# A change to a kernel

A Trainium2 kernel in Tile for eight cores. Each change is traced through the code before it is run; then its result is given, and at the end why.

## The inputs

From the reference program:

~~~python
D_MODEL = 2048
BATCH = 1
SEQ = 512
DEPTH = 1
GRID_W = 64
CTX_LEN = 256
CHUNK = 128
ROWS_PER_CHUNK = CHUNK // GRID_W
MIX_W = D_MODEL
A_WIDTH = MIX_W // 2
A_HEADS = 8
A_HEAD_DIM = A_WIDTH // A_HEADS
B_WIDTH = MIX_W - A_WIDTH
B_HEADS = 4
B_DV = B_WIDTH // B_HEADS
B_DK = B_DV // 2
B_KEY_W = B_HEADS * B_DK
GATE_RANK = 16
GATE_TAU = 16.0
FFN_HIDDEN = -(-8 * D_MODEL // (3 * 256)) * 256
P_IN = 2 * A_WIDTH + 2 * B_KEY_W + 2 * B_WIDTH + 2 * GATE_RANK
EPS = 1e-6
kernel_name = 'hybrid_gmlp_gla_prefix_dit'
_drawn_inputs = setup_float32
def setup_float32(seed: int = 0) -> dict:
    key = jax.random.key(0)
    ks = iter(jax.random.split(key, 32))
    f32 = jnp.float32
    def nrm(shape, scale=1.0):
        return jax.random.normal(next(ks), shape, f32) * scale
    def gain(shape):
        return 1.0 + nrm(shape, 0.05)
    L = DEPTH
    return {
        'x': nrm((BATCH, SEQ, D_MODEL)),
        'c': nrm((BATCH, D_MODEL)),
        'ctx': nrm((BATCH, CTX_LEN, D_MODEL)),
        'c_ctx': nrm((D_MODEL,)),
        'w_mod': nrm((L, D_MODEL, 6 * D_MODEL), 0.5 * D_MODEL ** -0.5),
        'b_mod': nrm((L, 6 * D_MODEL), 0.01),
        'g_pre_mix': gain((L, D_MODEL)),
        'g_post_mix': gain((L, D_MODEL)),
        'g_pre_ffn': gain((L, D_MODEL)),
        'g_post_ffn': gain((L, D_MODEL)),
        'w_in': nrm((L, D_MODEL, P_IN), D_MODEL ** -0.5),
        'gmlp_ln_g': gain((L, A_WIDTH)),
        'gmlp_ln_b': nrm((L, A_WIDTH), 0.01),
        'gmlp_ws': nrm((L, A_HEADS, CHUNK, CHUNK), CHUNK ** -0.5),
        'gmlp_bs': gain((L, A_HEADS, CHUNK)),
        'gla_wd2_fwd': nrm((L, GATE_RANK, B_KEY_W), GATE_RANK ** -0.5),
        'gla_bd_fwd': nrm((L, B_KEY_W), 0.1),
        'gla_wd2_bwd': nrm((L, GATE_RANK, B_KEY_W), GATE_RANK ** -0.5),
        'gla_bd_bwd': nrm((L, B_KEY_W), 0.1),
        'gla_out_g': gain((L, B_WIDTH)),
        'w_out': nrm((L, MIX_W, D_MODEL), MIX_W ** -0.5),
        'w_ffn_in': nrm((L, D_MODEL, 2 * FFN_HIDDEN), D_MODEL ** -0.5),
        'w_ffn_out': nrm((L, FFN_HIDDEN, D_MODEL), FFN_HIDDEN ** -0.5),
    }
def setup_float32(seed=0):
    import zlib
    import numpy as np
    out = dict(_drawn_inputs(seed))
    spreads = {}
    factors = {'ctx': 2.773,
     'c_ctx': 4.233,
     'b_mod': 3.519,
     'g_post_mix': 3.499,
     'g_pre_ffn': 2.853,
     'g_post_ffn': 3.79,
     'gmlp_ln_g': 6.208,
     'gmlp_ln_b': 64.0,
     'gmlp_bs': 6.447,
     'gla_wd2_fwd': 3.473,
     'gla_bd_fwd': 8.0,
     'gla_wd2_bwd': 2.837,
     'gla_bd_bwd': 8.0,
     'gla_out_g': 6.951}
    for name, (base, spread) in spreads.items():
        noise = np.random.default_rng([zlib.crc32(name.encode()), seed]).standard_normal(out[name].shape)
        drawn = base * np.exp(spread * noise) if base else spread * noise
        out[name] = __import__('jax').numpy.asarray(drawn.astype(out[name].dtype))
    for name, factor in factors.items():
        out[name] = (out[name] * factor).astype(out[name].dtype)
    return out
def setup_inputs():
    return {k: jnp.asarray(v).astype(jnp.bfloat16) for k, v in setup_float32(0).items()}
~~~

## The kernel

This version passes the check below. Parts that the changes do not touch are left out, as marked.

~~~python
import contextlib
import numpy as np
import concourse.bass as bass
from concourse import mybir
from concourse.libnrt import PhysicalAddress, get_dma_mask_from_physical, logical_to_physical_core_id
BF = mybir.dt.bfloat16
F32 = mybir.dt.float32
AF = mybir.ActivationFunctionType
OP = mybir.AluOpType
ORDERED = {mybir.EngineType.Activation, mybir.EngineType.SP, mybir.EngineType.Pool, mybir.EngineType.PE, mybir.EngineType.DVE}
RG = [list(range(8))]
D = 2048
KT = 16
EPS = 1e-6
CLAMP = 38.0
HID = 704
DBG = {}
def input_shard_spec():
    return {"w_ffn_out": (None, None, ("core_a", "core_b", "hbm"))}
def _decay_tables():
    t = np.arange(128)
    tabs = np.zeros((128, 2, 640), np.float32)
    for d in range(2):
        def span(lo, hi):
            return ((t >= lo) & (t < hi)).astype(np.float32)
# ... lines 26 to 60 left out
C_ID, C_REP, C_TAB = 0, 128, 256
C_TOT = C_TAB + 1280
C_MF = C_TOT + 2
C_W = C_MF + 256
class Mem:
    def __init__(self, pool):
        self.pool, self.n = pool, 0
    def at(self, off, shape, dt, name):
        return self.pool.tile(list(shape), dt, name=name, tag=name, offset=off)
def kernel(tc, ins, outs):
# ... lines 71 to 81 left out
    dma = nc.sync.dma_start
    with tc.sbuf_pool(name="small", bufs=1) as sm, tc.sbuf_pool(name="big", bufs=1) as bigp, \
            tc.psum_pool(name="psum", bufs=8) as pp, contextlib.ExitStack() as order:
        order.enter_context(tc.manual_schedule(engines=ORDERED))
        def ps(shape, dt=F32):
            return pp.tile(list(shape), dt, name="ps", tag="ps")
        def t(shape, dt, name, bufs=None):
            if bufs:
                return sm.tile(list(shape), dt, name=name, tag=name, bufs=bufs)
            return sm.tile(list(shape), dt, name=name, tag=name)
        big = Mem(bigp)
        mm = nc.tensor.matmul
# ... lines 94 to 100 left out
        wm2 = big.at(R4, [128, 3, KT, 256], BF, "wm2")
# ... lines 102 to 105 left out
        PCS = ((0, 4), (4, 8), (8, 12), (12, 14), (14, 16))
# ... lines 107 to 112 left out
        WA = [big.at(R1 + 6144 + 1024 * w, [128, KT, 32], BF, "WA%d" % w) for w in range(2)]
# ... lines 114 to 123 left out
        W_D, W_K, W_VV, W_V = 0, 32, 160, 288
        def ldw(dst0, n, src, parts=1):
            kn = KT // parts
            for p in range(parts):
                dma(out=win[:, kn * p:kn * p + kn, dst0:dst0 + n], in_=wi[0, 128 * kn * p:128 * kn * (p + 1), src].rearrange("(k p) c -> p k c", p=128))
        def ldm(kh, m):
            dma(out=wm1[kh][m][:], in_=wmod[0, 1024 * kh:1024 * kh + 1024, bass.ds(pid * 256 + 2048 * m, 256)].rearrange("(k p) c -> p k c", p=128))
# ... lines 131 to 135 left out
        dma(out=xown[0:64, :], in_=xd[0, bass.ds(pid * 64, 64), :])
        dma(out=xown[64:96, :], in_=cd[0, bass.ds(pid * 32, 32), :])
        ldm(0, 0)
        ldm(0, 1)
        dma(out=rowb[0:2, :], in_=bmod[0, 0:4096].rearrange("(m c) -> m c", c=2048)[:, bass.ds(pid * 256, 256)])
        dma(out=rowb[2:3, :], in_=ins["g_pre_mix"][:, bass.ds(pid * 256, 256)])
# ... lines 142 to 146 left out
        dma(out=wd2s[0:16, 0:128], in_=ins["gla_wd2_fwd"][0, :, hcol])
        dma(out=wd2s[16:32, 128:256], in_=ins["gla_wd2_bwd"][0, :, hcol])
        dma(out=wd2s[32:33, 0:128], in_=ins["gla_bd_fwd"][:, hcol])
        dma(out=wd2s[32:33, 128:256], in_=ins["gla_bd_bwd"][:, hcol])
        def ldk(q, n):
            dma(out=win[:, 4 * q:4 * q + 4 * n, W_K:W_K + 128], in_=wi[0, 512 * q:512 * q + 512 * n, bass.ds((pid // 2) * 128 + ((pid + 1) % 2) * 512 + 2048, 128)].rearrange("(k p) c -> p k c", p=128))
# ... lines 153 to 164 left out
        eps_t = t([128, 1], F32, "eps_t")
# ... lines 166 to 170 left out
        ones = ones_t[:]
# ... lines 172 to 174 left out
        def rsqrt(dst, src, n=1):
            nc.gpsimd.tensor_tensor(out=dst, in0=src, in1=half_t[0:src.shape[0], 0:n], op=OP.pow)
        c1 = tc.collective(replica_groups=RG, shared_outs=[modT[:], ssall[:], dT[0:32, :], kqT[:]] + [q[:] for q in xg], sems=9)
        cc = c1.__enter__()
# ... lines 179 to 184 left out
        ss = t([96, 2], F32, "ss")
        nc.scalar.activation(junk[:], xown[:, 0:1024], AF.Square, accum_out=ss[:, 0:1])
        nc.vector.tensor_tensor_reduce(out=junk2[:], in0=xown[:, 1024:2048], in1=xown[:, 1024:2048], scale=1.0, scalar=0.0, op0=OP.mult, op1=OP.add, accum_out=ss[:, 1:2])
        ms = t([96, 1], F32, "ms")
        nc.vector.tensor_tensor(out=ms[:], in0=ss[:, 0:1], in1=ss[:, 1:2], op=OP.add)
        rs = t([96, 1], F32, "rs")
        nc.scalar.activation(rs[:], ms[:], AF.Ln, scale=1.0 / D, bias=eps_t[0:96, :])
        nc.scalar.activation(rs[:], rs[:], AF.Exp, scale=-0.5)
        diag = t([96, 96], BF, "diag")
        nc.vector.tensor_scalar(out=diag[:], in0=ident[0:96, 0:96], scalar1=rs[:], scalar2=None, op0=OP.mult)
        qA = [big.at(R6 + 512 * d, [128, 4, 64], BF, "qA%d" % d) for d in range(2)]
        qB = [big.at(R6 + 1024 + 512 * d, [128, 4, 2, 32], BF, "qB%d" % d) for d in range(2)]
        kA = [big.at(R6 + 2048 + 1024 * d, [128, 4, 128], BF, "kA%d" % d) for d in range(2)]
        kB = [big.at(R6 + 4096 + 2048 * d, [128, 4, 2, 128], BF, "kB%d" % d) for d in range(2)]
        kD = [big.at(R6 + 8192 + 4096 * d, [128, 4, 4, 128], BF, "kD%d" % d) for d in range(2)]
        for d in range(2):
            for z in (kA, kB, kD):
                nc.gpsimd.memset(z[d][:], 0.0)
        pcr = ps([128, 32], BF)
        nc.tensor.transpose(pcr[:], rows[0:32, :], ident[0:32, 0:32])
        cs = t([128, 2, KT], BF, "cs")
        nc.scalar.activation(cs[:].rearrange("p c k -> p (c k)"), pcr[:], AF.Silu)
        lnexp()
        pwm = ps([128, 256])
        def warm(n):
            for i in range(n):
                mm(pwm[:], lhsT=ident, rhs=cst[:, 0:256], start=True, stop=True)
        xch = []
        for q in range(4):
            px = ps([128, 4, 96])
            for k in range(4):
                mm(px[:, k, :], lhsT=xown[:, 128 * (4 * q + k):128 * (4 * q + k) + 128], rhs=diag[:], start=True, stop=True)
            xch.append(px)
        nc.vector.tensor_copy(xsb[0][:], xch[0][:])
        nc.scalar.copy(xsb[1][:], xch[1][:])
# ... lines 220 to 222 left out
        def modulate(k):
# ... lines 224 to 226 left out
            for (c0, c1_, w, s0, s1) in ((0, 256, 1, 64, 96), (256, 768, 0, 0, 64)):
                dst = xT[:, k, c0:c1_].rearrange("p (r c) -> p r c", r=8)
                sc, sh = modT[:, R, 4 * h + w:4 * h + w + 1], modT[:, R, 4 * h + 2 + w:4 * h + 3 + w]
                if k in (8, 10, 11, 12, 14) and w == 1:
                    nc.gpsimd.tensor_scalar(out=dst, in0=src[:, :, s0:s1], scalar1=sc, scalar2=sh, op0=OP.mult, op1=OP.add)
                elif w == 0 or k % 4 == 3 and k < 15 or k == 9:
                    nc.vector.tensor_scalar(out=dst, in0=src[:, :, s0:s1], scalar1=sc, scalar2=sh, op0=OP.mult, op1=OP.add)
                else:
                    nc.scalar.activation(dst, src[:, :, s0:s1], AF.Identity, scale=sc, bias=sh)
        def send_x(q):
            inc = cc.remote_dma_broadcast_einops(xg[q][:].rearrange("p r k c -> p r (k c)"), xsb[q][:].rearrange("p k c -> p (k c)"), remote_sem=s_x[q], repeat="R p f -> S p R f")
            cc.wait_inc(s_x[q], inc, acquire=[xg[q][:]])
        send_x(0)
        prb = ps([128, 2, 4], BF)
# ... lines 241 to 244 left out
        NW = [[[0, 0], [0, 0]], [[0, 0], [5, 0]]]
# ... lines 246 to 258 left out
        inc = cc.remote_dma_broadcast_einops(modT[:], msend[:].rearrange("p h s c -> p (h s c)"), remote_sem=s_mod, repeat="R p f -> S p R f")
        cc.wait_inc(s_mod, inc, acquire=[modT[:]])
        send_x(1)
        nc.gpsimd.memset(win[0:1, 4, W_K:W_K + 1], 0.0)
# ... lines 263 to 287 left out
        inc = 0
        for (lo, hi, c0, c1_) in ((0, 64, 256, 768), (64, 96, 0, 256)):
            inc += cc.remote_dma_broadcast_einops(dT[0:32, c0:c1_].rearrange("p (r c) -> p r c", r=8), dsb[:, lo:hi], remote_sem=s_d, repeat="R p f -> S p R f")
        cc.wait_inc(s_d, inc, acquire=[dT[0:32, :]])
        send_x(2)
        send_x(3)
        send_x(4)
        nc.gpsimd.memset(cst[0:1, 256:257], 0.0)
        dma(out=cst[:, 256:C_W], in_=ctab[:, 256:C_W])
        def ldvv(h):
            dma(out=win[:, 8 * h:8 * h + 8, W_VV:W_VV + 128], in_=wi[0, 1024 * h:1024 * h + 1024, bass.ds(pid * 128 + 3072, 128)].rearrange("(k p) c -> p k c", p=128))
        ldvv(0)
        GOFF = R5
# ... lines 301 to 311 left out
        EC = big.at(GOFF + 27648, [128, 2, 2, 128], BF, "EC")
# ... lines 313 to 319 left out
        def kproj(ka, kb):
            for (pd, c0, c1_) in ((pkx_, 256, 768), (pkc_, 0, 256)):
                for k in range(ka, kb):
                    mm(pd[:], lhsT=win[:, k, W_K:W_K + 128], rhs=xT[:, k, c0:c1_], start=(k == 0), stop=(k == KT - 1))
        pls = [ps([128, 512]) for pr in range(3)]
        zm = big.at(R1 + 4096, [128, 512], F32, "zm")
        def la_pl(pr):
            for c in range(2):
                n = 2 * pr + c
                mm(pls[pr][:, 256 * c:256 * c + 256], lhsT=dT[:, 128 * n:128 * n + 128], rhs=wd2s[:], start=True, stop=True)
        def la_abs(pr):
            nc.scalar.activation(azs[pr][:], pls[pr][:], AF.Abs)
        def la_exp(pr):
            nc.scalar.activation(azs[pr][:], azs[pr][:], AF.Exp, scale=-1.0)
        def la_ln(pr):
            nc.scalar.activation(azs[pr][:], azs[pr][:], AF.Ln, bias=1.0)
        def la_min(pr):
            nc.vector.scalar_tensor_tensor(out=la[:, 2 * pr:2 * pr + 2, :].rearrange("p n c -> p (n c)"), in0=pls[pr][:], scalar=0.0, in1=azs[pr][:], op0=OP.min, op1=OP.subtract)
# ... lines 338 to 359 left out
        for arm in tc.SwitchCoreId([mybir.EngineType.Pool]):
            rank = arm.logical % 8
            me = arm.logical - rank
            for r in (rank ^ 1, rank):
                phys = logical_to_physical_core_id(me + r, arm.node_id_4)
                pa = PhysicalAddress.from_phys(phys, node_id=arm.node_id_4)
                cc.remote_dma(kqT[:, rank % 2, :], kq[:], remote_sem=s_kq, pid=pa.pnc, routing_id=pa.rid, dma_engine_mask=get_dma_mask_from_physical(int(arm) % 128, phys))
        cc.wait_inc(s_kq, 32, acquire=[kqT[:]])
        nc.gpsimd.memset(win[0:1, 8, W_VV:W_VV + 1], 0.0)
        ldvv(1)
        dma(out=ws[:], in_=ins["gmlp_ws"][0, bass.ds(pid, 1), :, :].rearrange("o i j -> (o i) j"))
        dma(out=lbrow[:], in_=ins["gmlp_ln_b"][:, bass.ds(pid * 128, 128)])
        dma(out=bs[:], in_=ins["gmlp_bs"][0, bass.ds(pid, 1), :])
        dma(out=psel[:], in_=pstab[bass.ds(pid, 1), :, :, :].rearrange("o a n b -> (o a) n b"))
        ldw(W_V, 128, bass.ds(pid * 128 + 1024, 128))
        dma(out=rowb2[0:4, :], in_=bmod[0, 4096:12288].rearrange("(m c) -> m c", c=2048)[:, bass.ds(pid * 256, 256)])
        for m, nm in enumerate(("g_post_mix", "g_pre_ffn", "g_post_ffn")):
            dma(out=rowb2[4 + m:5 + m, :], in_=ins[nm][:, bass.ds(pid * 256, 256)])
        dma(out=rowb2[7:8, 0:128], in_=ins["gla_out_g"][:, bass.ds(pid * 128, 128)])
        dma(out=rowb2[8:9, 0:128], in_=ins["gmlp_ln_g"][:, bass.ds(pid * 128, 128)])
        dma(out=wug[:, :, 0:128], in_=wi[0, :, bass.ds(pid * 128, 128)].rearrange("(k p) c -> p k c", p=128))
        dma(out=wug[:, :, 128:256], in_=wi[0, :, bass.ds(pid * 128 + 4096, 128)].rearrange("(k p) c -> p k c", p=128))
        dma(out=xres[:], in_=xd[0, :, bass.ds(pid * 256, 256)].rearrange("(t p) c -> p t c", p=128))
        def ldm2(m, k0, k1):
            dma(out=wm2[:, m, k0:k1, :], in_=wmod[0, 128 * k0:128 * k1, bass.ds(pid * 256 + 2048 * (m + 2), 256)].rearrange("(k p) c -> p k c", p=128))
        ldm2(0, 0, KT)
        ldm2(1, 0, KT)
        def ldwout(h):
            dma(out=wout[:, 8 * h:8 * h + 8, :], in_=ins["w_out"][0, 1024 * h:1024 * h + 1024, bass.ds(pid * 256, 256)].rearrange("(k p) c -> p k c", p=128))
# ... lines 389 to 396 left out
        def mul(o, a, b):
            nc.vector.tensor_tensor(out=o, in0=a, in1=b, op=OP.mult)
        def e1(d, n):
            pe = ps([128, 512])
            mm(pe[:], lhsT=la[:, 2 + n, 128 * d:128 * d + 128], rhs=tabs[:, d, 0:512], start=True, stop=True)
            nc.scalar.activation(E1[d][:, n, :, :].rearrange("p g i -> p (g i)"), pe[:], AF.Exp)
        def ed(d):
            pdd = ps([128, 4, 128])
            for n in range(4):
                mm(pdd[:, n, :], lhsT=la[:, 2 + n, 128 * d:128 * d + 128], rhs=tabs[:, d, 512:640], start=True, stop=True)
            nc.vector.tensor_scalar(out=Dc[d][:], in0=pdd[:], scalar1=CLAMP, scalar2=-CLAMP, op0=OP.min, op1=OP.max)
            nc.scalar.activation(EDq[d][:], Dc[d][:], AF.Exp)
            nc.scalar.activation(EDk[d][:], Dc[d][:], AF.Exp, scale=-1.0)
        def vtile(n):
            pv = ps([128, 128])
            c0 = 256 + 128 * n
            for k in range(KT):
                mm(pv[:], lhsT=xT[:, k, c0:c0 + 128], rhs=win[:, k, W_V:W_V + 128], start=(k == 0), stop=(k == KT - 1))
            return lambda: nc.scalar.activation(vg[:, n, :], pv[:], AF.Gelu_apprx_tanh)
        def mulk(d):
            kl = 0 if d == 0 else 64
            mul(kI[d][:, 2:6, :], kx, E1[d][:, :, 3, :])
            mul(kA[d][:, :, kl:kl + 64], kx[:, :, kl:kl + 64], E1[d][:, :, 0, kl:kl + 64])
            for b in range(2):
                k0 = 64 * b + (0 if d == 0 else 32)
                mul(kB[d][:, :, b, k0:k0 + 32], kx[:, :, k0:k0 + 32], E1[d][:, :, 1, k0:k0 + 32])
        def mulq(d):
            ql = 64 if d == 0 else 0
            mul(qI[d][:], qx, E1[d][:, :, 2, :])
            mul(qA[d][:], qx[:, :, ql:ql + 64], E1[d][:, :, 0, ql:ql + 64])
            for b in range(2):
                q0 = 64 * b + (32 if d == 0 else 0)
                mul(qB[d][:, :, b, :], qx[:, :, q0:q0 + 32], E1[d][:, :, 1, q0:q0 + 32])
        def muld(d):
            mul(qD[d][:], qx, EDq[d][:])
            for b in range(4):
                mul(kD[d][:, :, b, 32 * b:32 * b + 32], kx[:, :, 32 * b:32 * b + 32], EDk[d][:, :, 32 * b:32 * b + 32])
# ... lines 434 to 452 left out
        def vvproj(*chunks):
            pv = [ps([128, 128]) for n in chunks]
            for h in range(2):
                for n, p in zip(chunks, pv):
                    for k in range(8 * h, 8 * h + 8):
                        mm(p[:], lhsT=xT[:, k, 128 * n:128 * n + 128], rhs=win[:, k, W_VV:W_VV + 128], start=(k == 0), stop=(k == KT - 1))
            for n, p in zip(chunks, pv):
                nc.scalar.copy(vv[:, n, :], p[:])
# ... lines 461 to 470 left out
        colb2 = t([128, 9, 2], F32, "colb2")
        nc.vector.tensor_copy(colb2[:, 0:7, :].rearrange("p m h -> p h m"), prb2[:, :, 0:7])
        nc.vector.tensor_copy(colb2[:, 7:9, 0], prb2[:, 0, 7:9])
        def trans(d):
            ptr = ps([128, 8, 128], BF)
            need = [0, 1] + ([2, 3, 4] if d == 0 else [3, 4, 5])
            for n in need:
                nc.tensor.transpose(ptr[:, n, :], kI[d][:, n, :], ident)
            lo, hi = need[2], need[4] + 1
            nc.scalar.copy(kIN[d][:, 0:2, :], ptr[:, 0:2, :])
            nc.scalar.copy(kIN[d][:, lo:hi, :], ptr[:, lo:hi, :])
# ... lines 482 to 484 left out
        def kv(d, n):
            mm(pkx[d][:, n, :], lhsT=kIN[d][:, 2 + n, :], rhs=vv[:, 2 + n, :], start=True, stop=True)
        def ctx_state(d):
            pkc = ps([128, 2, 128])
            for n in range(2):
                mm(pkc[:, n, :], lhsT=kIN[d][:, n, :], rhs=vv[:, n, :], start=True, stop=True)
            pkx.append(ps([128, 4, 128]))
            for n in (0, 1, 2) if d == 0 else (3, 2, 1):
                kv(d, n)
            nc.scalar.copy(Sc[d][:], pkc[:, corder[d][0], :])
            nc.vector.scalar_tensor_tensor(out=Sf[d][xorder[d][0]][:], in0=Sc[d][:], scalar=tot[:, d, corder[d][1]:corder[d][1] + 1], in1=pkc[:, corder[d][1], :], op0=OP.mult, op1=OP.add)
        def state_bf(d, n):
            if d == 0:
                nc.gpsimd.tensor_scalar(out=Sb[d][:, n, :], in0=Sf[d][n][:], scalar1=128.0 ** -0.5, scalar2=None, op0=OP.mult)
            else:
                nc.scalar.activation(Sb[d][:, n, :], Sf[d][n][:], AF.Copy, scale=128.0 ** -0.5)
        def states(d):
            for ii in range(3):
                n, m = xorder[d][ii:ii + 2]
                nc.vector.scalar_tensor_tensor(out=Sf[d][m][:], in0=Sf[d][n][:], scalar=tot[:, d, 2 + n:3 + n], in1=pkx[d][:, n, :], op0=OP.mult, op1=OP.add)
                state_bf(d, m)
        def scores(d):
            psc = ps([128, 4, 128])
            for n in range(4):
                for b in range(4):
                    mm(psc[:, n, 32 * b:32 * b + 32], lhsT=kD[d][:, n, b, :], rhs=qD[d][:, n, 32 * b:32 * b + 32], start=(n == 0 and b == 0), stop=False)
                for b in range(2):
                    q0 = 64 * b + (32 if d == 0 else 0)
                    mm(psc[:, n, q0:q0 + 32], lhsT=kB[d][:, n, b, :], rhs=qB[d][:, n, b, :], start=False, stop=False)
                ql = 64 if d == 0 else 0
                mm(psc[:, n, ql:ql + 64], lhsT=kA[d][:, n, :], rhs=qA[d][:, n, :], start=False, stop=(n == 3))
            msk = cst[:, C_MF + 128 * d:C_MF + 128 * d + 128].unsqueeze(1).to_broadcast([128, 4, 128])
            nc.vector.scalar_tensor_tensor(out=scS[d][:], in0=psc[:], scalar=128.0 ** -0.5, in1=msk, op0=OP.mult, op1=OP.mult)
        uT = t([128, 4, 128], BF, "uT")
        gh = t([128, 4, 128], BF, "gh")
        G = t([128, 4, 128], F32, "G")
        pug = {}
        def ug(n, j, k0=0, k1=KT, fill=None):
            if k0 == 0:
                pug[n, j] = ps([128, 128])
            c0 = 256 + 128 * n
            for k in range(k0, k1):
                mm(pug[n, j][:], lhsT=wug[:, k, 128 * j:128 * j + 128], rhs=xT[:, k, c0:c0 + 128], start=(k == 0), stop=(k == KT - 1))
                if fill:
                    next(fill)
        def uact(n):
            nc.scalar.activation(uT[:, n, :], pug[n, 0][:], AF.Gelu_apprx_tanh)
        def gact(n):
            nc.scalar.activation(gh[:, n, :], pug[n, 1][:], AF.Tanh, scale=0.5)
            nc.vector.scalar_tensor_tensor(out=G[:, n, :], in0=gh[:, n, :], scalar=1.0, in1=pug[n, 1][:], op0=OP.add, op1=OP.mult)
        def steps(g, n=100):
            for _ in range(n):
                if next(g, "end") == "end":
                    return
        st = t([128, 4, 6], F32, "st")
        def bn(n):
            nc.vector.bn_stats(st[:, n, :], vg[:, n, :])
        wf = ins["w_ffn_in"]
        wfih = [big.at(r, [128, 8, 2 * HID], BF, "wfi%d" % i) for i, r in enumerate((R1, R2))]
        def ldwfi(h, q, part):
            ks = 1024 * h + 512 * q
            for (o, n, so) in (((0, 256, 0),), ((768, 256, 8 * HID),),
                               ((256, 448, 256),), ((1024, 384, 8 * HID + 256), (704, 64, 8 * HID + 640)))[part]:
                dma(out=wfih[h][:, 4 * q:4 * q + 4, o:o + n], in_=wf[0, ks:ks + 512, bass.ds(pid * HID + so, n)].rearrange("(k p) c -> p k c", p=128))
        def gated_ldwfi(*pieces):
            h, q, part = pieces[0]
            o = (0, 768, 256, 1024)[part]
            nc.gpsimd.memset(wfih[h][0:1, 4 * q:4 * q + 4, o:o + 1], 0.0)
            for p in pieces:
                ldwfi(*p)
# ... lines 555 to 584 left out
        for tt in range(4):
# ... lines 586 to 590 left out
        outgh = t([128, 1], F32, "outgh")
        nc.vector.tensor_scalar(out=outgh[:], in0=colb2[:, 7, 0:1], scalar1=0.5, scalar2=None, op0=OP.mult)
        def vstat(lo, hi):
            for n in range(lo, hi):
                nc.vector.bn_aggr(mv[:, n, :], st[:, n, :])
            nc.vector.tensor_scalar(out=vr[:, lo:hi], in0=mv[:, lo:hi, 1], scalar1=EPS, scalar2=None, op0=OP.add)
            rsqrt(vr2[:, lo:hi], vr[:, lo:hi], hi - lo)
        def vnorm(lo, hi):
            for n in range(lo, hi):
                nc.vector.tensor_scalar(out=vn[:, n, :], in0=vg[:, n, :], scalar1=mv[:, n, 0:1], scalar2=vr2[:, n:n + 1], op0=OP.subtract, op1=OP.mult)
        vstat(0, 3)
        vact3 = vtile(3)
        ug(0, 0)
        pb = ps([128, 128])
        mm(pb[:], lhsT=lbrow[:], rhs=wsum[:], start=True, stop=False)
        mm(pb[:], lhsT=ones[0:1, :], rhs=bs[:], start=False, stop=True)
        bsb = t([128, 128], F32, "bsb")
        nc.scalar.copy(bsb[:], pb[:])
        uact(0)
        vact3()
        bn(3)
        vstat(3, 4)
        def mod2(pm_, wt):
            for h in range(2):
                for k in range(KT):
                    mm(pm_[:, h:h + 1], lhsT=wt[:, k, 128 * h:128 * h + 128], rhs=cs[:, 0, k:k + 1], start=(k == 0), stop=(k == KT - 1))
                    if k % 2:
                        yield
        pos = [ps([128, 2, 128]) for i in range(2)]
        sq = big.at(GOFF, [128, 512], BF, "sq")
        pss = ps([4, 128])
        for m in (1, 0):
            for n in (2 * m + 1, 2 * m):
                pon = pos[m][:, n % 2, :]
                for d in range(2):
                    mm(pon, lhsT=vv[:, 2 + n, :], rhs=scS[d][:, n, :], start=(d == 0), stop=False)
                for d in range(2):
                    mm(pon, lhsT=Sb[d][:, n, :], rhs=qI[d][:, n, :], start=False, stop=(d == 1))
            nc.scalar.activation(sq[:, 256 * m:256 * m + 256], pos[m][:].rearrange("p n i -> p (n i)"), AF.Square)
        lnexp()
        ug(1, 0, 0, 8)
        for n in (3, 2, 1, 0):
            mm(pss[:], lhsT=sel4[:, 3 - n:7 - n], rhs=sq[:, 128 * n:128 * n + 128], start=(n == 3), stop=(n == 0))
        ssm = big.at(GOFF + 6144, [4, 128], BF, "ssm")
        nc.vector.tensor_copy(ssm[:], pss[:])
        nc.vector.memset(wout[0:1, 8, 0:1], 0.0)
        inc = cc.remote_dma_broadcast_einops(ssall[:], ssm[:], remote_sem=s_ss, repeat="R p f -> S (R p) f")
        cc.wait_inc(s_ss, inc, acquire=[ssall[:]])
        ldwout(1)
        ldwfi(0, 0, 0)
        ug(0, 1)
        vnorm(0, 4)
        mcol = t([128, 8], F32, "mcol")
        P1c, S2c, A2c, P3c = [mcol[:, 2 * m:2 * m + 2] for m in range(4)]
        P1, P3 = mpar[:, 0, :], mpar[:, 1, :]
        hl = t([128, 2, 2], BF, "hl")
        def split(col):
            nc.vector.tensor_copy(hl[:, 0, :], col)
            nc.vector.tensor_tensor(out=hl[:, 1, :], in0=col, in1=hl[:, 0, :], op=OP.subtract)
        def row_bcast(dst):
            pb_ = ps([128, 2, 128])
            for h in range(2):
                for i in range(2):
                    mm(pb_[:, h, :], lhsT=hl[:, i, h:h + 1].to_broadcast([128, 128]), rhs=ident, start=(i == 0), stop=(i == 1))
            nc.scalar.copy(dst, pb_[:].rearrange("p h c -> p (h c)"))
# ... lines 656 to 659 left out
        def part(p, lo, hi):
            return p[0][:] if lo == 0 else p[1][:, 128 * lo - 128:128 * hi - 128]
        for lo, hi in ((0, 1), (1, 4)):
            for n in range(lo, hi):
# ... lines 664 to 669 left out
        def mix(lo, hi):
            nc.vector.scalar_tensor_tensor(out=a1[:, lo:hi, :], in0=part(pa, lo, hi).rearrange("p (n i) -> p n i", i=128), scalar=colb2[:, 8, 0:1], in1=bsb[:].unsqueeze(1).to_broadcast([128, hi - lo, 128]), op0=OP.mult, op1=OP.add)
        def gate(n):
            nc.vector.tensor_tensor(out=ab[:, n, 0, :], in0=a1[:, n, :], in1=uT[:, n, :], op=OP.mult)
            nc.vector.tensor_tensor(out=ab[:, n, 1, :], in0=oR[:, n, :], in1=G[:, n, :], op=OP.mult)
        ge = t([128, 128], F32, "ge")
        gsil = [lambda: nc.scalar.activation(ge[:], pug[0, 1][:], AF.Exp, scale=-1.0),
                lambda: nc.scalar.activation(ge[:], ge[:], AF.Ln, bias=1.0),
                lambda: nc.scalar.activation(ge[:], ge[:], AF.Exp, scale=-1.0)]
        for (lo, hi) in ((0, 1), (1, 2), (2, 4)):
            mix(lo, hi)
            r = rb[:, 128 * lo:128 * hi]
            if lo == 0:
                gsil[0]()
            nc.scalar.activation(r, part(psr, lo, hi), AF.Ln, scale=1.0 / 256.0, bias=eps_t[:])
            if lo == 0:
                gsil[1]()
            nc.scalar.activation(r, r, AF.Exp, scale=-0.5)
            if lo == 0:
                gsil[2]()
            if lo == 0:
                nc.vector.scalar_tensor_tensor(out=G[:, 0, :], in0=ge[:], scalar=2.0, in1=pug[0, 1][:], op0=OP.mult, op1=OP.mult)
            nc.vector.scalar_tensor_tensor(out=oR[:, lo:hi, :].rearrange("p n i -> p (n i)"), in0=pos[lo // 2][:, lo % 2:lo % 2 + hi - lo, :].rearrange("p n i -> p (n i)"), scalar=outgh[:], in1=r, op0=OP.mult, op1=OP.mult)
            if lo == 0:
                gate(0)
        nc.scalar.preload_act_table(AF.Gelu_apprx_tanh)
        pm0 = ps([128, 2])
        ug(1, 1, fill=mod2(pm0[:], wm2[:, 0, :, :]))
        nc.vector.tensor_tensor(out=P1c, in0=pm0[:], in1=colb2[:, 0, :], op=OP.add)
        nc.vector.tensor_tensor(out=P1c, in0=P1c, in1=colb2[:, 4, :], op=OP.mult)
        split(P1c)
        uact(1)
        gact(1)
        gate(1)
        yall = [big.at(R5 + 7168 + 4096 * i, [128, 8, 2, 128], BF, "yall%d" % i) for i in range(4)]
        hall = [big.at(R5 + 23552 + 4096 * i, [128, 8, 2, 128], BF, "hall%d" % i) for i in range(4)]
        x1 = big.at(R6, [128, 4, 256], F32, "x1")
        N0 = R6 + 4096
        ws_ = [big.at(N0 + 1024 * i, [128, 256], F32, "w%d" % i) for i in range(2)]
        hbs = [big.at(N0 + 4096 + 512 * i, [128, 256], BF, "hb%d" % i) for i in range(2)]
        hss = [big.at(N0 + 5120 + 512 * i, [128, 256], BF, "hs%d" % i) for i in range(2)]
        sls = [big.at(N0 + 6144 + 512 * i, [128, 128], F32, "sl%d" % i) for i in range(3)]
        s3 = t([128, 4], F32, "s3")
        sg3 = t([128, 4, 8], F32, "sg3")
        def send_y(tt, cc, sem):
            inc = cc.remote_dma_broadcast_einops(yall[tt][:].rearrange("p r s c -> p r (s c)"), ab[:, tt, :, :].rearrange("p s c -> p (s c)"), remote_sem=sem, repeat="R p f -> S p R f")
            cc.wait_inc(sem, inc, acquire=[yall[tt][:]])
        def y_chain(tt, cc, sem_s, sem_h):
            py = ps([128, 256])
            for k in range(KT):
                if k == 8:
                    yield
                mm(py[:], lhsT=yall[tt][:, k % 8, k // 8, :], rhs=wout[:, k, :], start=(k == 0), stop=(k == KT - 1))
            yield
            w = ws_[tt % 2]
            nc.vector.tensor_tensor(out=w[:], in0=py[:], in1=P1, op=OP.mult)
            j = t([128, 256], BF, "nj", bufs=2)
            nc.scalar.activation(j[:], py[:], AF.Square, scale=D ** -0.5, accum_out=sums[:, tt, 0:1])
            j = t([128, 256], BF, "nj", bufs=2)
            nc.scalar.activation(j[:], w[:], AF.Square, scale=D ** -0.5, accum_out=sums[:, tt, 1:2])
# ... lines 730 to 732 left out
            inc = cc.remote_dma_broadcast_einops(sg[:, tt, 0:8, :], sums[:, tt, :], remote_sem=sem_s, repeat="R p f -> S p R f")
            cc.wait_inc(sem_s, inc, acquire=[sg[:, tt, 0:8, :]])
            yield
            sr = t([128, 4], F32, "sr", bufs=2)
# ... lines 737 to 755 left out
            inc = cc.remote_dma_broadcast_einops(hall[tt][:].rearrange("p r h c -> p r (h c)"), hs[:], remote_sem=sem_h, repeat="R p f -> S p R f")
            cc.wait_inc(sem_h, inc, acquire=[hall[tt][:]])
            yield
        wfo = big.at(R3, [128, 44, 256], BF, "wfo")
        hida = [big.at((R4, R4 + 11264, R5, R5 + 11264)[i], [128, 44, 128], BF, "hida%d" % i) for i in range(4)]
        hown = [big.at(R4 + 22528 + 1536 * i, [128, 6, 128], BF, "hown%d" % i) for i in range(4)]
        ofin = [big.at((R7, R7 + 4096, R6 + 11776, R4 + 28672)[i], [128, 8, 256], BF, "ofin%d" % i) for i in range(4)]
        def ffn_in_tile(tt):
            def hmul(pq, off):
                for k in range(KT):
                    mm(pq, lhsT=wfih[k // 8][:, k % 8, off:off + 128], rhs=hall[tt][:, k // 2, k % 2, :], start=(k == 0), stop=(k == KT - 1))
            for tiles in ((0, 1), (2, 3), (4,)):
                pabs = {}
                for i in tiles:
                    pabs[i] = ps([128, 2, 128])
                    hmul(pabs[i][:, 0, :], 128 * i)
                    yield
                for i in tiles:
                    hmul(pabs[i][:, 1, :], HID + 64 + 128 * i)
                    nc.scalar.activation(sls[i % 3][:], pabs[i][:, 0, :], AF.Silu)
                    nc.vector.tensor_tensor(out=hown[tt][:, i, :], in0=sls[i % 3][:], in1=pabs[i][:, 1, :], op=OP.mult)
                    yield
            pab = ps([128, 128])
            hmul(pab[:], 640)
            sl = sls[2]
            nc.scalar.activation(sl[64:128, :], pab[0:64, :], AF.Silu)
            nc.vector.tensor_tensor(out=hown[tt][64:128, 5, :], in0=sl[64:128, :], in1=pab[64:128, :], op=OP.mult)
            yield
        def send_hid(tt, cc, sem):
            inc = cc.remote_dma_broadcast_einops(hida[tt][:, 0:40, :].rearrange("p (r i) c -> p r (i c)", r=8), hown[tt][:, 0:5, :].rearrange("p i c -> p (i c)"), remote_sem=sem, repeat="R p f -> S p R f")
            for j in range(4):
                inc += cc.remote_dma_broadcast_einops(hida[tt][:, 40 + j, :], hown[tt][64 + 16 * j:80 + 16 * j, 5, :], remote_sem=sem, repeat="R p f -> S (R p) f")
            cc.wait_inc(sem, inc, acquire=[hida[tt][:]])
        c1.__exit__(None, None, None)
        with tc.collective(replica_groups=RG, shared_outs=[sg[:, :, 0:8, :]] + [r[:] for r in yall] + [h[:] for h in hall], sems=12) as cc:
            s_y, s_s, s_h = cc.sems[0:4], cc.sems[4:8], cc.sems[8:12]
            C = [y_chain(tt, cc, s_s[tt], s_h[tt]) for tt in range(4)]
            F = [ffn_in_tile(tt) for tt in range(4)]
            A, A2, W, B, Q1, Q2, H, T = (lambda tt: next(C[tt]),) * 8
            def AA(tt):
                A(tt)
                A2(tt)
            def Q(tt):
                Q1(tt)
                Q2(tt)
            send_y(0, cc, s_y[0])
            nc.gpsimd.memset(wm2[0:1, 2, 0, 0:1], 0.0)
            ldm2(2, 0, KT)
            send_y(1, cc, s_y[1])
            gated_ldwfi((0, 1, 0))
            ug(2, 0)
            uact(2)
            A(0)
            row_bcast(P1)
            A2(0)
            W(0)
            B(0)
            gated_ldwfi((1, 0, 0), (1, 1, 0), (0, 0, 1))
            Q1(0)
            pm12 = ps([128, 4])
            ug(2, 1, fill=mod2(pm12[:, 0:2], wm2[:, 1, :, :]))
            gact(2)
            gate(2)
            send_y(2, cc, s_y[2])
            Q2(0)
            ug(3, 0, fill=mod2(pm12[:, 2:4], wm2[:, 2, :, :]))
            uact(3)
            H(0)
            nc.vector.tensor_tensor(out=mcol[:, 2:6], in0=pm12[:], in1=colb2[:, 1:3, :].rearrange("p m h -> p (m h)"), op=OP.add)
            nc.vector.scalar_tensor_tensor(out=A2c, in0=A2c, scalar=1.0, in1=colb2[:, 5, :], op0=OP.add, op1=OP.mult)
            A(1)
            A2(1)
            T(0)
            W(1)
            B(1)
            gated_ldwfi((0, 1, 1))
            ug(3, 1)
            gact(3)
            gate(3)
# ... lines 835 to 842 left out
            H(1)
            steps(F[0], 2)
            Q1(2)
            A(3)
            T(1)
            A2(3)
            Q2(2)
            H(2)
            W(3)
            B(3)
            gated_ldwfi((0, 0, 2))
            steps(F[0], 1)
            T(2)
            gated_ldwfi((0, 1, 2), (1, 0, 2))
            Q1(3)
            steps(F[0], 1)
            steps(F[1], 2)
            Q2(3)
            H(3)
            steps(F[1], 2)
            T(3)
            gated_ldwfi((1, 1, 2), (0, 0, 3), (0, 1, 3), (1, 0, 3), (1, 1, 3))
            steps(F[2], 4)
            steps(F[3], 4)
            wm3 = big.at(R7, [128, KT, 256], BF, "wm3")
            nc.gpsimd.memset(wm3[0:1, 0, 0:1], 0.0)
            dma(out=wm3[:], in_=wmod[0, :, bass.ds(pid * 256 + 2048 * 5, 256)].rearrange("(k p) c -> p k c", p=128))
            nc.gpsimd.memset(wfo[0:1, :, 0:1], 0.0)
            wfv = ins["w_ffn_out"][0].rearrange("(r h) c -> r h c", r=8)
            for r in range(8):
                dma(out=wfo[:, 5 * r:5 * r + 5, :], in_=wfv[r, 0:640, :].rearrange("(i p) c -> p i c", p=128))
            for j in range(4):
                for r in range(8):
                    dma(out=wfo[16 * r:16 * r + 16, 40 + j, :], in_=wfv[r, 640 + 16 * j:656 + 16 * j, :])
            steps(F[0])
            steps(F[1], 1)
            pm3 = ps([128, 2])
            steps(mod2(pm3, wm3))
            nc.vector.tensor_tensor(out=P3c, in0=pm3[:], in1=colb2[:, 3, :], op=OP.add)
            nc.vector.tensor_tensor(out=P3c, in0=P3c, in1=colb2[:, 6, :], op=OP.mult)
            split(P3c)
            steps(F[1], 3)
            row_bcast(P3)
            steps(F[1])
        w3s = [big.at(N0 + 1024 * i, [128, 256], F32, "w3%d" % i) for i in range(2)]
        obs = [big.at(N0 + 2048 + 512 * i, [128, 256], BF, "ob%d" % i) for i in range(4)]
        def f_chain(tt, cc, sem_s, sem_o):
            po = ps([128, 256])
            for k in range(44):
                mm(po[:], lhsT=hida[tt][:, k, :], rhs=wfo[:, k, :], start=(k == 0), stop=(k == 43))
            yield
            j = t([128, 256], BF, "nj", bufs=2)
            nc.scalar.activation(j[:], po[:], AF.Square, accum_out=s3[:, tt:tt + 1])
            w = w3s[tt % 2]
            nc.vector.tensor_tensor(out=w[:], in0=po[:], in1=P3, op=OP.mult)
            inc = cc.remote_dma_broadcast_einops(sg3[:, tt, :].unsqueeze(2), s3[:, tt:tt + 1], remote_sem=sem_s, repeat="R p f -> S p R f")
            cc.wait_inc(sem_s, inc, acquire=[sg3[:, tt, :]])
            yield
            r3 = t([128, 1], F32, "r3", bufs=2)
            nc.vector.tensor_reduce(out=r3[:], in_=sg3[:, tt, :], axis=mybir.AxisListType.X, op=OP.add)
            nc.scalar.activation(r3[:], r3[:], AF.Ln, scale=1.0 / D, bias=eps_t[:])
            nc.scalar.activation(r3[:], r3[:], AF.Exp, scale=-0.5)
            ob = obs[tt]
            nc.vector.scalar_tensor_tensor(out=ob[:], in0=w[:], scalar=r3[:], in1=x1[:, tt, :], op0=OP.mult, op1=OP.add)
            parts = [slice(128 * i // len(sem_o), 128 * (i + 1) // len(sem_o)) for i in range(len(sem_o))]
            for p, sem in zip(parts, sem_o):
                inc = cc.remote_dma_broadcast_einops(ofin[tt][p], ob[p], remote_sem=sem, repeat="R p f -> S p R f")
                cc.wait_inc(sem, inc, acquire=[ofin[tt][p]])
            yield
            for p in parts:
                dma(out=out[0, 128 * tt + p.start:128 * tt + p.stop, :], in_=ofin[tt][p].rearrange("p r c -> p (r c)"))
            yield
        with tc.collective(replica_groups=RG, shared_outs=[sg3[:]] + [h[:] for h in hida] + [o[:] for o in ofin], sems=15) as cc:
            s_i, s_3, s_o = cc.sems[0:4], cc.sems[4:8], cc.sems[8:15]
            send_hid(0, cc, s_i[0])
            send_hid(1, cc, s_i[1])
            for tt in range(2, 4):
                steps(F[tt])
                send_hid(tt, cc, s_i[tt])
            lnexp()
            O = [f_chain(tt, cc, s_3[tt], s_o[tt:tt + 1] if tt < 3 else s_o[3:7]) for tt in range(4)]
            for step in range(8):
                for tt in range(4):
                    if tt <= step < tt + 4:
                        next(O[tt])
~~~

## The check

Each version is built for the chip and then run in the instruction-level simulator with its race detector on. The run must end, and the outputs must be finite and agree with the reference within bounds. A version can fail by a data race, a semaphore race, a deadlock, NaN or inf, wrong values, a read of memory that it has not written, or a refusal by the build. The simulator fills memory that was never written with NaN and refuses most reads of bytes that still belong to an earlier tile. Tile gives a tile its slot at its first write; tiles of one tag take their slots in the order in which the code first writes them, while other ready work may be reordered; a deadlock over slots is found when the kernel is built.

## Change 1, to the kernel above

~~~diff
--- before.py
+++ after.py
@@ -204,6 +204,8 @@
         nc.tensor.transpose(pcr[:], rows[0:32, :], ident[0:32, 0:32])
         cs = t([128, 2, KT], BF, "cs")
         nc.scalar.activation(cs[:].rearrange("p c k -> p (c k)"), pcr[:], AF.Silu)
+        csf = t([128, KT], F32, "csf")
+        nc.gpsimd.tensor_copy(csf[:], cs[:, 0, :])
         lnexp()
         pwm = ps([128, 256])
         def warm(n):
@@ -616,6 +618,27 @@
                     mm(pm_[:, h:h + 1], lhsT=wt[:, k, 128 * h:128 * h + 128], rhs=cs[:, 0, k:k + 1], start=(k == 0), stop=(k == KT - 1))
                     if k % 2:
                         yield
+        def modacc(eng, wt, acc, k0, k1):
+            for k in range(k0, k1):
+                if k == k0:
+                    eng.tensor_scalar(out=acc, in0=wt[:, k, :], scalar1=csf[:, k:k + 1], scalar2=None, op0=OP.mult)
+                else:
+                    eng.scalar_tensor_tensor(out=acc, in0=wt[:, k, :], scalar=csf[:, k:k + 1], in1=acc, op0=OP.mult, op1=OP.add)
+                yield
+        def modhl(eng, acc, hl_):
+            eng.tensor_copy(hl_[:, 0, :], acc)
+            eng.tensor_tensor(out=hl_[:, 1, :], in0=acc, in1=hl_[:, 0, :], op=OP.subtract)
+        def modsum(pm_, *hls):
+            for h in range(2):
+                for j, hl_ in enumerate(hls):
+                    for i in range(2):
+                        mm(pm_[:, h:h + 1], lhsT=hl_[:, i, 128 * h:128 * h + 128], rhs=ones[:, 0:1], start=(i == 0 and j == 0), stop=(i == 1 and j == len(hls) - 1))
+        accs = [t([128, 256], F32, "acc%d" % i) for i in range(3)]
+        hls_ = [t([128, 2, 256], BF, "mhl%d" % i) for i in range(3)]
+        accP1 = modacc(nc.gpsimd, wm2[:, 0, :, :], accs[0][:], 0, KT)
+        accS2 = modacc(nc.gpsimd, wm2[:, 1, :, :], accs[1][:], 0, 5)
+        accS2v = modacc(nc.vector, wm2[:, 1, :, :], accs[2][:], 5, KT)
+        steps(accP1, 6)
         pos = [ps([128, 2, 128]) for i in range(2)]
         sq = big.at(GOFF, [128, 512], BF, "sq")
         pss = ps([4, 128])
@@ -636,6 +659,7 @@
         nc.vector.memset(wout[0:1, 8, 0:1], 0.0)
         inc = cc.remote_dma_broadcast_einops(ssall[:], ssm[:], remote_sem=s_ss, repeat="R p f -> S (R p) f")
         cc.wait_inc(s_ss, inc, acquire=[ssall[:]])
+        steps(accP1, 4)
         ldwout(1)
         ldwfi(0, 0, 0)
         ug(0, 1)
@@ -694,10 +718,7 @@
                 gate(0)
         nc.scalar.preload_act_table(AF.Gelu_apprx_tanh)
         pm0 = ps([128, 2])
-        ug(1, 1, fill=mod2(pm0[:], wm2[:, 0, :, :]))
-        nc.vector.tensor_tensor(out=P1c, in0=pm0[:], in1=colb2[:, 0, :], op=OP.add)
-        nc.vector.tensor_tensor(out=P1c, in0=P1c, in1=colb2[:, 4, :], op=OP.mult)
-        split(P1c)
+        ug(1, 1)
         uact(1)
         gact(1)
         gate(1)
@@ -786,6 +807,34 @@
             for j in range(4):
                 inc += cc.remote_dma_broadcast_einops(hida[tt][:, 40 + j, :], hown[tt][64 + 16 * j:80 + 16 * j, 5, :], remote_sem=sem, repeat="R p f -> S (R p) f")
             cc.wait_inc(sem, inc, acquire=[hida[tt][:]])
+        w3s = [big.at(N0 + 1024 * i, [128, 256], F32, "w3%d" % i) for i in range(2)]
+        obs = [big.at(N0 + 2048 + 512 * i, [128, 256], BF, "ob%d" % i) for i in range(4)]
+        def f_chain(tt, cc, sem_s, sem_o):
+            po = ps([128, 256])
+            for k in range(44):
+                mm(po[:], lhsT=hida[tt][:, k, :], rhs=wfo[:, k, :], start=(k == 0), stop=(k == 43))
+            yield
+            j = t([128, 256], BF, "nj", bufs=2)
+            nc.scalar.activation(j[:], po[:], AF.Square, accum_out=s3[:, tt:tt + 1])
+            w = w3s[tt % 2]
+            nc.vector.tensor_tensor(out=w[:], in0=po[:], in1=P3, op=OP.mult)
+            inc = cc.remote_dma_broadcast_einops(sg3[:, tt, :].unsqueeze(2), s3[:, tt:tt + 1], remote_sem=sem_s, repeat="R p f -> S p R f")
+            cc.wait_inc(sem_s, inc, acquire=[sg3[:, tt, :]])
+            yield
+            r3 = t([128, 1], F32, "r3", bufs=2)
+            nc.vector.tensor_reduce(out=r3[:], in_=sg3[:, tt, :], axis=mybir.AxisListType.X, op=OP.add)
+            nc.scalar.activation(r3[:], r3[:], AF.Ln, scale=1.0 / D, bias=eps_t[:])
+            nc.scalar.activation(r3[:], r3[:], AF.Exp, scale=-0.5)
+            ob = obs[tt]
+            nc.vector.scalar_tensor_tensor(out=ob[:], in0=w[:], scalar=r3[:], in1=x1[:, tt, :], op0=OP.mult, op1=OP.add)
+            parts = [slice(128 * i // len(sem_o), 128 * (i + 1) // len(sem_o)) for i in range(len(sem_o))]
+            for p, sem in zip(parts, sem_o):
+                inc = cc.remote_dma_broadcast_einops(ofin[tt][p], ob[p], remote_sem=sem, repeat="R p f -> S p R f")
+                cc.wait_inc(sem, inc, acquire=[ofin[tt][p]])
+            yield
+            for p in parts:
+                dma(out=out[0, 128 * tt + p.start:128 * tt + p.stop, :], in_=ofin[tt][p].rearrange("p r c -> p (r c)"))
+            yield
         c1.__exit__(None, None, None)
         with tc.collective(replica_groups=RG, shared_outs=[sg[:, :, 0:8, :]] + [r[:] for r in yall] + [h[:] for h in hall], sems=12) as cc:
             s_y, s_s, s_h = cc.sems[0:4], cc.sems[4:8], cc.sems[8:12]
@@ -801,24 +850,36 @@
             send_y(0, cc, s_y[0])
             nc.gpsimd.memset(wm2[0:1, 2, 0, 0:1], 0.0)
             ldm2(2, 0, KT)
+            steps(accP1, 6)
+            modhl(nc.vector, accs[0][:], hls_[0])
             send_y(1, cc, s_y[1])
             gated_ldwfi((0, 1, 0))
+            steps(accS2, 5)
             ug(2, 0)
             uact(2)
+            steps(accS2v, 5)
             A(0)
+            modsum(pm0, hls_[0])
+            nc.vector.tensor_tensor(out=P1c, in0=pm0[:], in1=colb2[:, 0, :], op=OP.add)
+            nc.vector.tensor_tensor(out=P1c, in0=P1c, in1=colb2[:, 4, :], op=OP.mult)
+            split(P1c)
+            A2(0)
             row_bcast(P1)
-            A2(0)
             W(0)
             B(0)
             gated_ldwfi((1, 0, 0), (1, 1, 0), (0, 0, 1))
             Q1(0)
             pm12 = ps([128, 4])
-            ug(2, 1, fill=mod2(pm12[:, 0:2], wm2[:, 1, :, :]))
+            ug(2, 1)
             gact(2)
             gate(2)
+            steps(accS2v)
             send_y(2, cc, s_y[2])
             Q2(0)
+            modhl(nc.vector, accs[2][:], hls_[2])
+            modhl(nc.vector, accs[1][:], hls_[1])
             ug(3, 0, fill=mod2(pm12[:, 2:4], wm2[:, 2, :, :]))
+            modsum(pm12, hls_[1], hls_[2])
             uact(3)
             H(0)
             nc.vector.tensor_tensor(out=mcol[:, 2:6], in0=pm12[:], in1=colb2[:, 1:3, :].rearrange("p m h -> p (m h)"), op=OP.add)
@@ -875,50 +936,30 @@
                 for r in range(8):
                     dma(out=wfo[16 * r:16 * r + 16, 40 + j, :], in_=wfv[r, 640 + 16 * j:656 + 16 * j, :])
             steps(F[0])
-            steps(F[1], 1)
-            pm3 = ps([128, 2])
-            steps(mod2(pm3, wm3))
-            nc.vector.tensor_tensor(out=P3c, in0=pm3[:], in1=colb2[:, 3, :], op=OP.add)
-            nc.vector.tensor_tensor(out=P3c, in0=P3c, in1=colb2[:, 6, :], op=OP.mult)
-            split(P3c)
-            steps(F[1], 3)
-            row_bcast(P3)
-            steps(F[1])
-        w3s = [big.at(N0 + 1024 * i, [128, 256], F32, "w3%d" % i) for i in range(2)]
-        obs = [big.at(N0 + 2048 + 512 * i, [128, 256], BF, "ob%d" % i) for i in range(4)]
-        def f_chain(tt, cc, sem_s, sem_o):
-            po = ps([128, 256])
-            for k in range(44):
-                mm(po[:], lhsT=hida[tt][:, k, :], rhs=wfo[:, k, :], start=(k == 0), stop=(k == 43))
-            yield
-            j = t([128, 256], BF, "nj", bufs=2)
-            nc.scalar.activation(j[:], po[:], AF.Square, accum_out=s3[:, tt:tt + 1])
-            w = w3s[tt % 2]
-            nc.vector.tensor_tensor(out=w[:], in0=po[:], in1=P3, op=OP.mult)
-            inc = cc.remote_dma_broadcast_einops(sg3[:, tt, :].unsqueeze(2), s3[:, tt:tt + 1], remote_sem=sem_s, repeat="R p f -> S p R f")
-            cc.wait_inc(sem_s, inc, acquire=[sg3[:, tt, :]])
-            yield
-            r3 = t([128, 1], F32, "r3", bufs=2)
-            nc.vector.tensor_reduce(out=r3[:], in_=sg3[:, tt, :], axis=mybir.AxisListType.X, op=OP.add)
-            nc.scalar.activation(r3[:], r3[:], AF.Ln, scale=1.0 / D, bias=eps_t[:])
-            nc.scalar.activation(r3[:], r3[:], AF.Exp, scale=-0.5)
-            ob = obs[tt]
-            nc.vector.scalar_tensor_tensor(out=ob[:], in0=w[:], scalar=r3[:], in1=x1[:, tt, :], op0=OP.mult, op1=OP.add)
-            parts = [slice(128 * i // len(sem_o), 128 * (i + 1) // len(sem_o)) for i in range(len(sem_o))]
-            for p, sem in zip(parts, sem_o):
-                inc = cc.remote_dma_broadcast_einops(ofin[tt][p], ob[p], remote_sem=sem, repeat="R p f -> S p R f")
-                cc.wait_inc(sem, inc, acquire=[ofin[tt][p]])
-            yield
-            for p in parts:
-                dma(out=out[0, 128 * tt + p.start:128 * tt + p.stop, :], in_=ofin[tt][p].rearrange("p r c -> p (r c)"))
-            yield
+            accP3 = modacc(nc.vector, wm3, accs[0][:], 0, KT)
+            for i in range(7):
+                steps(F[1], 1)
+                steps(accP3, 1)
+            steps(accP3, 2)
         with tc.collective(replica_groups=RG, shared_outs=[sg3[:]] + [h[:] for h in hida] + [o[:] for o in ofin], sems=15) as cc:
             s_i, s_3, s_o = cc.sems[0:4], cc.sems[4:8], cc.sems[8:15]
             send_hid(0, cc, s_i[0])
             send_hid(1, cc, s_i[1])
-            for tt in range(2, 4):
-                steps(F[tt])
-                send_hid(tt, cc, s_i[tt])
+            for i in range(7):
+                steps(F[2], 1)
+                steps(accP3, 1)
+            send_hid(2, cc, s_i[2])
+            modhl(nc.vector, accs[0][:], hls_[0])
+            steps(F[3], 2)
+            pm3 = ps([128, 2])
+            modsum(pm3, hls_[0])
+            nc.vector.tensor_tensor(out=P3c, in0=pm3[:], in1=colb2[:, 3, :], op=OP.add)
+            nc.vector.tensor_tensor(out=P3c, in0=P3c, in1=colb2[:, 6, :], op=OP.mult)
+            split(P3c)
+            steps(F[3], 2)
+            row_bcast(P3)
+            steps(F[3])
+            send_hid(3, cc, s_i[3])
             lnexp()
             O = [f_chain(tt, cc, s_3[tt], s_o[tt:tt + 1] if tt < 3 else s_o[3:7]) for tt in range(4)]
             for step in range(8):
~~~

### Trace

1. The diff, hunk by hunk.
 - `csf` [128,16] F32 in `sm`, filled by a Pool copy of `cs[:, 0, :]`.
 - New `modacc`, `modhl`, `modsum`; `accs` (3 x [128,256] F32), `hls_` (3 x [128,2,256] BF); `accP1` advances 6, then 4.
 - `ug(1, 1)` loses its fill; the P1c block leaves.
 - `w3s`, `obs`, `f_chain` are defined earlier.
 - Second collective: accP1's last 6, `modhl`, `accS2`, `accS2v`, `modsum(pm0...)`, P1c before `A2(0)`, `modsum(pm12...)`.
 - P3: `accP3` reads `wm3` (R7) on DVE, across the third collective's entry; `modsum(pm3...)` sits between F[3] steps.

2. Generator counts. `modacc` yields once per k. accP1: 6 + 4 + 6 = 16, k = 0..15. accS2: k = 0..4, 5 steps. accS2v: k = 5..15 is 11; 5, then the rest (6). accP3: 7 + 2 + 7 = 16. Each first trip (k0 = 0 or 5) writes with `tensor_scalar`, so no accumulator is read before written. Every sum is complete before its `modhl`.

3. FFN counts. `ffn_in_tile` yields 4 + 4 + 2 + 1 = 11. The printed steps give F[1] 2 + 2 = 4, so seven single steps finish it. F[2] has 4, plus 7. F[3] has 4, plus 2, 2 and the rest. Lines 835 to 842 are left out; extra steps there would only make the loops end early. `send_hid(2)` and `send_hid(3)` follow full tiles.

4. Arithmetic. acc[p,c] = sum over k of wt[p,k,c]*cs[p,k]; `modsum` then multiplies lhsT `hl_[:, i, 128h:128h+128]` by `ones[:, 0:1]`, giving the sum over p in column h. That equals `mod2`. The hi/lo pair keeps about 16 bits. pm12[:, 0:2] takes block m=1 and 2:4 takes m=2, matching `colb2[:, 1:3, :]`. The definition of `ones_t` is left out; `ones[0:1, :]` shows it is sliced on partitions, as a taller tile would be.

5. PSUM accumulate bits. In pm12, do the new starts damage columns 2:4? `ug(3, 0, fill=...)` calls `next` 16 times and mod2 has 16 yields, the last after h=1, k=15, so that group is finished before modsum. The Trainium skill's PSUM page says a first-matmul flag clears bits over the bank, not data. Columns 2, 3 and then 0 keep their sums. With two hls, start is at j=0, i=0 only and stop at j=1, i=1. The groups run one at a time, so no partial sum is lost.

6. PSUM slots (8 of tag `ps`). pm0's first write moves to after `A(0)`: py(0) is open, pug[2,0] has been read by `uact(2)`, pm0 is read by the P1c add, and `row_bcast` follows. pm12's first write moves later, just after pug[3,0]. pm3 arises with two F[3] tiles open, then pb_. None has its reader behind something waiting for its slot. The printed live set stays well below eight there.

7. P1 order. `split(P1c)` precedes `row_bcast(P1)`, which precedes `W(0)`, the first reader of P1. `A(0)` and `A2(0)` contain only matmuls up to their yields. The move keeps producer before consumer.

8. accs[0] and hls_[0] reuse. `modhl` reads accs[0], and modsum(pm0) reads hls_[0], long before accP3 and the second modhl. These are ordinary tracked accesses. DVE to DVE and Pool to DVE waits are Tile's.

9. wm2 lifetime. It holds R4..R4+24576; hown starts at R4+22528. The last wm2 readers are accS2v (before `send_y(2)`) and the fill in `ug(3, 0)`, all ahead of F[0]'s first hown write. accP1 first reads wm2[:,0], loaded by `ldm2(0, 0, KT)` earlier in the code. `ldm2(2...)` touches block 2 only.

10. Pool waits. The csf copy needs `cs`, from rows, the transpose and Silu, none of which needs a later Pool instruction. accP1 needs the ldm2(0) load, which is issued earlier on SP; lines 389 to 396 are left out. `accS2` sits after `gated_ldwfi((0, 1, 0))`, whose wfih[0] tile already holds its slot from `ldwfi(0, 0, 0)`. The DVE `modhl` on accs[0] waits for Pool's six steps; Pool has issued send_y(0), whose data DVE produced earlier. No cycle shows.

11. wm3 against ofin. wm3 covers R7..R7+8192; ofin[0] is R7..R7+4096 and ofin[1] is R7+4096..R7+8192, both shared outs of the third collective. Before, wm3 was fully read ahead of that entry; now seven accP3 steps (k = 9..15) come after it. Can a peer write ofin[0] while DVE still reads wm3? A peer sends ofin[0] only after its `sg3` has this core's s3. That s3 needs this core's po, whose matmuls follow modsum(pm3) in PE order; the TensorE page says matmuls start and complete in program order. modsum needs modhl, which needs accP3's end. So the remote write follows the last read causally.

12. Could the entry instead hang? If readying ofin waits for wm3's release, it waits for accP3's last DVE step. Ahead of that on DVE are F[2]'s products, needing PE over wfih and hall, and ACT's Silu; hall was acquired in the second collective. None needs `send_hid(0)` or `send_hid(1)`, which sit behind the entry. The effect is delay, not a cycle.

13. Moved definitions. `w3s` at N0 overlaps ws_, created earlier in both versions; wm3, the tile now created after it, lies at R7. Slots are taken at first write, inside f_chain, so nothing shifts.

14. Operand rules. Pool touches SBUF only (cs, wm2, csf, accs), satisfying the no-PSUM rule. DVE's modhl and modacc inputs all start at partition 0. The accumulators are F32. Whether Pool takes `scalar_tensor_tensor` is a point on which the Trainium skill does not say. New space is 64 + 3072 + 3072 bytes per partition; the total cannot be formed.

15. Weighing. No printed fault remains. The riskiest new access is accP3's read of wm3 under ofin's bytes, closed by `modsum(pm3, hls_[0])` standing ahead of every f_chain matmul on PE. The residual risks are a build refusal over the Pool operation or space, and a cycle at the collective's entry. A pass is the forecast.

Verdict before the run: it passes the check (chance of passing: 75 in 100).

### Result

The version was refused by the build.

~~~text
ValueError: I-2048: Engine Pool is invalid for TensorScalarPtr instruction. Must be DVE. A scalar_tensor_tensor runs only on the Vector engine (DVE), and the compiler refuses the program. Use nc.vector.scalar_tensor_tensor
~~~

## Trying a fix

The message, I-2048, says that a `scalar_tensor_tensor`, the TensorScalarPtr instruction it names, runs only on DVE and that engine Pool is invalid for it. Change 1 issues one from the second trip on in `modacc`: `accP1` and `accS2` pass `nc.gpsimd`, so `steps(accP1, 6)` meets it at k = 1 after a `tensor_scalar` at k = 0. Pool would issue 15 for `accP1` and 4 for `accS2`. A repair must multiply and add in two Pool instructions, with an F32 place for the product. The unchanged kernel already runs pointer `tensor_scalar` and `tensor_tensor` on Pool. `accs[2]` is idle until `accS2v`, which the code issues after all 21 Pool steps, so it can hold the product without a new tile. `accS2v` and `accP3` are on DVE and keep the fused form.

~~~diff
--- before.py
+++ after.py
@@ -619,8 +619,11 @@
                     if k % 2:
                         yield
-        def modacc(eng, wt, acc, k0, k1):
+        def modacc(eng, wt, acc, k0, k1, tmp=None):
             for k in range(k0, k1):
                 if k == k0:
                     eng.tensor_scalar(out=acc, in0=wt[:, k, :], scalar1=csf[:, k:k + 1], scalar2=None, op0=OP.mult)
+                elif tmp is not None:
+                    eng.tensor_scalar(out=tmp, in0=wt[:, k, :], scalar1=csf[:, k:k + 1], scalar2=None, op0=OP.mult)
+                    eng.tensor_tensor(out=acc, in0=acc, in1=tmp, op=OP.add)
                 else:
                     eng.scalar_tensor_tensor(out=acc, in0=wt[:, k, :], scalar=csf[:, k:k + 1], in1=acc, op0=OP.mult, op1=OP.add)
@@ -636,6 +639,6 @@
         accs = [t([128, 256], F32, "acc%d" % i) for i in range(3)]
         hls_ = [t([128, 2, 256], BF, "mhl%d" % i) for i in range(3)]
-        accP1 = modacc(nc.gpsimd, wm2[:, 0, :, :], accs[0][:], 0, KT)
-        accS2 = modacc(nc.gpsimd, wm2[:, 1, :, :], accs[1][:], 0, 5)
+        accP1 = modacc(nc.gpsimd, wm2[:, 0, :, :], accs[0][:], 0, KT, accs[2][:])
+        accS2 = modacc(nc.gpsimd, wm2[:, 1, :, :], accs[1][:], 0, 5, accs[2][:])
         accS2v = modacc(nc.vector, wm2[:, 1, :, :], accs[2][:], 5, KT)
         steps(accP1, 6)
~~~

Pool now issues only forms that the passing kernel uses there, and each step still yields once, so the counts of 16 and 5 hold. `accS2v` first writes `accs[2]` after Pool's last read of it, a tracked wait on work that needs no later DVE instruction. No space is added to the change's own. What the refusal may have hidden is the space total and `wm3` being read past the entry that shares `ofin`; those leave moderate risk. Chance of passing: 73 in 100.

The patched version passed the check.

The pass confirms that the build accepts both Pool instructions, and that neither the change's space nor `wm3` beside `ofin` fails the check; it was not run on a chip. The patch cures the fault and keeps on Pool the sums that the change put there. The try's "A repair must multiply and add in two Pool instructions" holds only for a repair that keeps them on Pool; the message itself offers `nc.vector.scalar_tensor_tensor`. "Pool now issues only forms that the passing kernel uses there" is too wide: the printed Pool `tensor_tensor` has `op=OP.pow`. Sharing `accs[2]` holds back `accS2v`; a tile of its own would avoid that.

## Why change 1 failed

The deciding rule pairs an instruction with an engine, and it comes from the build's message. Before the change these lines were protected because the P1 and S2 sums ran through `mod2`, as matmuls on the tensor engine, and because each printed `scalar_tensor_tensor` was on `nc.vector`. `modacc` was the first printed helper to take its engine as an argument.

On a chip. The build refuses this version, so no program exists and nothing reaches a chip.

The trace in hindsight. Step 14 stopped short, and step 15 went wrong. Step 14 checked Pool's memories and the start partitions and left open whether Pool takes `scalar_tensor_tensor`; step 15 then forecast a pass and listed the Pool operation only as a residual risk. That assumed that an unverified pair of engine and operation would build. Step 15's "No printed fault remains" is false, because the Pool calls in `modacc` are printed.

The kernel before the change gave a warning. Its visible Pool compute calls are `memset`, `tensor_scalar` and `tensor_tensor`, while `la_min`, `states`, `mix` and `f_chain` all issue their `scalar_tensor_tensor` on `nc.vector`. The two branches of `modacc` also differ in instruction, so a legal first trip does not cover the second. This pattern is evidence and not proof.

Step 2's counts hold, and the patched version keeps them. It also keeps the `accP3` order that step 11 traces.

To carry over. When a change passes an engine as a parameter, list each instruction that it issues on each engine, later loop branches included, and look for that exact pair elsewhere in the kernel. A `scalar_tensor_tensor` must be on `nc.vector`.
